# Final RMSNorm tail: splitting the per-row scaling and gain between the Scalar and GpSimd engines, with matching semaphores

A Trainium2 kernel in raw Bass, reviewed for correctness before it was run.

## The reference

~~~python
import math
import jax, jax.numpy as jnp
from jax import lax
import numpy as np
D_MODEL = 1024
BATCH = 1
SEQ = 512
DEPTH = 1
N_MIXERS = 4
N_HEADS_PER_MIXER = 4
N_HEADS_TOTAL = N_MIXERS * N_HEADS_PER_MIXER
HEAD_DIM = D_MODEL // N_HEADS_TOTAL
GROUP_W = N_HEADS_PER_MIXER * HEAD_DIM
MIX_WIDTH = N_MIXERS * GROUP_W
PROJ_W = 12 * GROUP_W + N_HEADS_PER_MIXER
DIL_PATTERNS = ((128, 1), (512, 4), (2048, 16))
DIFF_DIM = HEAD_DIM // 2
MOBA_BLOCK = 256
MOBA_TOPK = 3
Q_BLOCK = 128
N_BUCKETS = 32
MAX_DISTANCE = 2048
N_BIAS_HEADS = 3 * N_HEADS_PER_MIXER
N_GROUPS = 4
EXPERTS_PER_GROUP = 8
N_EXPERTS = N_GROUPS * EXPERTS_PER_GROUP
TOP_K_INNER = 2
D_EXPERT = D_MODEL // 4
RMS_EPS = 1e-6
NEG_INF = -1e30
kernel_name = "hybrid_dilated_diff_moba_fox_hmoe"
def rmsnorm(x, g):
    xf = x.astype(jnp.float32)
    y = xf * lax.rsqrt(jnp.mean(xf * xf, axis=-1, keepdims=True) + RMS_EPS)
    return (y * g.astype(jnp.float32)).astype(x.dtype)
def t5_bucket(dist):
    max_exact = N_BUCKETS // 2
    d = jnp.maximum(dist, 0)
    df = jnp.maximum(d, 1).astype(jnp.float32)
    large = max_exact + (jnp.log(df / max_exact) / math.log(MAX_DISTANCE / max_exact)
                         * (N_BUCKETS - max_exact)).astype(jnp.int32)
    large = jnp.minimum(large, N_BUCKETS - 1)
    return jnp.where(d < max_exact, d, large)
def _unblock(o):
    nb, B, H, Q, d = o.shape
    return o.transpose(1, 2, 0, 3, 4).reshape(B, H, nb * Q, d)
def dilated_attention(q, k, v, bias_h):
    B, H, S, hd = q.shape
    scale = hd ** -0.5
    def block(i):
        t0 = i * Q_BLOCK
        t = t0 + jnp.arange(Q_BLOCK)
        qb = lax.dynamic_slice_in_dim(q, t0, Q_BLOCK, axis=2)
        outs, lses = [], []
        for window, dil in DIL_PATTERNS:
            steps = jnp.arange(window // dil + 1)
            pos = t[:, None] - steps[None, :] * dil
            valid = pos >= 0
            idx = jnp.maximum(pos, 0)
            kg = k[:, :, idx]
            vg = v[:, :, idx]
            bias = bias_h[:, t5_bucket(steps * dil)]
            s = jnp.einsum('bhqd,bhqkd->bhqk', qb, kg).astype(jnp.float32) * scale + bias[None, :, None, :]
            s = jnp.where(valid, s, NEG_INF)
            m = jnp.max(s, axis=-1, keepdims=True)
            p = jnp.exp(s - m)
            l = jnp.sum(p, axis=-1, keepdims=True)
            outs.append(jnp.einsum('bhqk,bhqkd->bhqd', (p / l).astype(v.dtype), vg))
            lses.append(m + jnp.log(l))
        alpha = jax.nn.softmax(jnp.concatenate(lses, axis=-1), axis=-1)
        o = alpha[..., 0:1] * outs[0] + alpha[..., 1:2] * outs[1] + alpha[..., 2:3] * outs[2]
        return o.astype(v.dtype)
    return _unblock(lax.map(block, jnp.arange(S // Q_BLOCK)))
def diff_attention(q1, q2, k1, k2, v, lam, bias_h):
    B, H, S, dd = q1.shape
    scale = dd ** -0.5
    kpos = jnp.arange(S)
    def block(i):
        t0 = i * Q_BLOCK
        t = t0 + jnp.arange(Q_BLOCK)
        causal = kpos[None, :] <= t[:, None]
        bias = bias_h[:, t5_bucket(t[:, None] - kpos[None, :])]
        def probs(q, k):
            qb = lax.dynamic_slice_in_dim(q, t0, Q_BLOCK, axis=2)
            s = jnp.einsum('bhqd,bhkd->bhqk', qb, k).astype(jnp.float32) * scale + bias
            return jax.nn.softmax(jnp.where(causal, s, NEG_INF), axis=-1)
        w = probs(q1, k1) - lam * probs(q2, k2)
        return jnp.einsum('bhqk,bhkd->bhqd', w.astype(v.dtype), v)
    return _unblock(lax.map(block, jnp.arange(S // Q_BLOCK)))
def moba_attention(q, k, v, bias_h):
    B, H, S, hd = q.shape
    scale = hd ** -0.5
    n_blk = -(-S // MOBA_BLOCK)
    pad = n_blk * MOBA_BLOCK - S
    k_pad = jnp.pad(k, ((0, 0), (0, 0), (0, pad), (0, 0)))
    v_pad = jnp.pad(v, ((0, 0), (0, 0), (0, pad), (0, 0)))
    k_blocks = k_pad.reshape(B, H, n_blk, MOBA_BLOCK, hd)
    v_blocks = v_pad.reshape(B, H, n_blk, MOBA_BLOCK, hd)
    k_mean = jnp.mean(k_blocks.astype(jnp.float32), axis=3)
    n_sel = min(MOBA_TOPK, n_blk)
    n_past = n_sel * MOBA_BLOCK
    bi = jnp.arange(B)[:, None, None, None]
    hi = jnp.arange(H)[None, :, None, None]
    in_blk = jnp.arange(MOBA_BLOCK)
    blk_ids = jnp.arange(n_blk)
    def block(i):
        t0 = i * Q_BLOCK
        t = t0 + jnp.arange(Q_BLOCK)
        own = t0 // MOBA_BLOCK
        qb = lax.dynamic_slice_in_dim(q, t0, Q_BLOCK, axis=2)
        gate = jnp.einsum('bhqd,bhnd->bhqn', qb.astype(jnp.float32), k_mean)
        gate = jnp.where(blk_ids < own, gate, NEG_INF)
        _, sel = lax.top_k(gate, n_sel)
        ok = jnp.repeat(sel < own, MOBA_BLOCK, axis=-1)
        kg = k_blocks[bi, hi, sel].reshape(B, H, Q_BLOCK, n_past, hd)
        vg = v_blocks[bi, hi, sel].reshape(B, H, Q_BLOCK, n_past, hd)
        pos = (sel[..., None] * MOBA_BLOCK + in_blk).reshape(B, H, Q_BLOCK, n_past)
        s_sel = (jnp.einsum('bhqd,bhqnd->bhqn', qb, kg).astype(jnp.float32) * scale
                 + bias_h[hi, t5_bucket(t[:, None] - pos)])
        s_sel = jnp.where(ok, s_sel, NEG_INF)
        own_pos = own * MOBA_BLOCK + in_blk
        k_own = lax.dynamic_slice_in_dim(k_pad, own * MOBA_BLOCK, MOBA_BLOCK, axis=2)
        v_own = lax.dynamic_slice_in_dim(v_pad, own * MOBA_BLOCK, MOBA_BLOCK, axis=2)
        s_own = (jnp.einsum('bhqd,bhkd->bhqk', qb, k_own).astype(jnp.float32) * scale
                 + bias_h[:, t5_bucket(t[:, None] - own_pos[None, :])])
        s_own = jnp.where(own_pos[None, :] <= t[:, None], s_own, NEG_INF)
        p = jax.nn.softmax(jnp.concatenate([s_sel, s_own], axis=-1), axis=-1).astype(v.dtype)
        return (jnp.einsum('bhqn,bhqnd->bhqd', p[..., :n_past], vg)
                + jnp.einsum('bhqk,bhkd->bhqd', p[..., n_past:], v_own))
    return _unblock(lax.map(block, jnp.arange(S // Q_BLOCK)))
def forgetting_attention(q, k, v, log_f):
    B, H, S, hd = q.shape
    scale = hd ** -0.5
    c = jnp.cumsum(log_f, axis=-1)
    kpos = jnp.arange(S)
    def block(i):
        t0 = i * Q_BLOCK
        t = t0 + jnp.arange(Q_BLOCK)
        qb = lax.dynamic_slice_in_dim(q, t0, Q_BLOCK, axis=2)
        c_q = lax.dynamic_slice_in_dim(c, t0, Q_BLOCK, axis=2)
        s = (jnp.einsum('bhqd,bhkd->bhqk', qb, k).astype(jnp.float32) * scale
             + c_q[..., None] - c[:, :, None, :])
        s = jnp.where(kpos[None, :] <= t[:, None], s, NEG_INF)
        p = jax.nn.softmax(s, axis=-1).astype(v.dtype)
        return jnp.einsum('bhqk,bhkd->bhqd', p, v)
    return _unblock(lax.map(block, jnp.arange(S // Q_BLOCK)))
def hybrid_mixer(h, w_in, w_out, lam_q1, lam_k1, lam_q2, lam_k2, subln_g, b_forget, rel_bias, lambda_init):
    B, S, _ = h.shape
    H = N_HEADS_PER_MIXER
    proj = h @ w_in
    qa, ka, va, qb, kb, vb, qc, kc, vc, qd, kd, vd, zf = jnp.split(
        proj, [GROUP_W * i for i in range(1, 13)], axis=-1)
    def heads(t):
        return t.reshape(B, S, H, -1).transpose(0, 2, 1, 3)
    def diff_heads(t):
        t = t.reshape(B, S, H, 2, DIFF_DIM)
        return t[..., 0, :].transpose(0, 2, 1, 3), t[..., 1, :].transpose(0, 2, 1, 3)
    bias_h = rel_bias.T.astype(jnp.float32)
    o_a = dilated_attention(heads(qa), heads(ka), heads(va), bias_h[0:H])
    q1, q2 = diff_heads(qb)
    k1, k2 = diff_heads(kb)
    lam = (jnp.exp(jnp.sum(lam_q1.astype(jnp.float32) * lam_k1.astype(jnp.float32)))
           - jnp.exp(jnp.sum(lam_q2.astype(jnp.float32) * lam_k2.astype(jnp.float32))) + lambda_init)
    o_b = diff_attention(q1, q2, k1, k2, heads(vb), lam, bias_h[H:2 * H])
    o_b = rmsnorm(o_b, subln_g) * (1.0 - lambda_init)
    o_c = moba_attention(heads(qc), heads(kc), heads(vc), bias_h[2 * H:3 * H])
    log_f = jax.nn.log_sigmoid(zf.astype(jnp.float32) + b_forget.astype(jnp.float32)).transpose(0, 2, 1)
    o_d = forgetting_attention(heads(qd), heads(kd), heads(vd), log_f)
    o = jnp.concatenate([o_a.astype(h.dtype), o_b.astype(h.dtype),
                         o_c.astype(h.dtype), o_d.astype(h.dtype)], axis=1)
    o = o.transpose(0, 2, 1, 3).reshape(B, S, MIX_WIDTH)
    return o @ w_out
def hier_moe(h, w_group, b_group, w_expert, b_expert, w_gate, w_up, w_down):
    B, S, D = h.shape
    t = h.reshape(-1, D)
    n_tok = t.shape[0]
    g_logits = (t @ w_group).astype(jnp.float32) + b_group.astype(jnp.float32)
    g_prob = jax.nn.softmax(g_logits, axis=-1)
    g_idx = jnp.argmax(g_logits, axis=-1)
    g_w = jnp.take_along_axis(g_prob, g_idx[:, None], axis=-1)
    e_all = ((t @ w_expert).astype(jnp.float32).reshape(n_tok, N_GROUPS, EXPERTS_PER_GROUP)
             + b_expert.astype(jnp.float32))
    e_logits = jnp.take_along_axis(e_all, g_idx[:, None, None], axis=1)[:, 0]
    top_v, top_i = lax.top_k(e_logits, TOP_K_INNER)
    comb = g_w * jax.nn.softmax(top_v, axis=-1)
    expert_id = g_idx[:, None] * EXPERTS_PER_GROUP + top_i
    combine = jnp.sum(jax.nn.one_hot(expert_id, N_EXPERTS, dtype=jnp.float32) * comb[..., None], axis=1)
    combine = combine.astype(t.dtype)
    out = jnp.zeros_like(t)
    for e in range(N_EXPERTS):
        hid = jax.nn.silu(t @ w_gate[e]) * (t @ w_up[e])
        out = out + combine[:, e:e + 1] * (hid @ w_down[e])
    return out.reshape(B, S, D)
def setup_inputs(seed: int = 0) -> dict:
    key = jax.random.key(seed)
    ks = jax.random.split(key, 21)
    f32 = jnp.float32
    def nrm(k, shape, scale):
        return jax.random.normal(k, shape, f32) * scale
    return {
        "x": nrm(ks[0], (BATCH, SEQ, D_MODEL), 1.0),
        "rel_bias": nrm(ks[1], (N_BUCKETS, N_BIAS_HEADS), 0.5),
        "ln1": 1.0 + nrm(ks[2], (DEPTH, D_MODEL), 0.02),
        "w_in": nrm(ks[3], (DEPTH, D_MODEL, PROJ_W), D_MODEL ** -0.5),
        "w_out": nrm(ks[4], (DEPTH, MIX_WIDTH, D_MODEL), MIX_WIDTH ** -0.5),
        "lam_q1": nrm(ks[5], (DEPTH, DIFF_DIM), 0.1),
        "lam_k1": nrm(ks[6], (DEPTH, DIFF_DIM), 0.1),
        "lam_q2": nrm(ks[7], (DEPTH, DIFF_DIM), 0.1),
        "lam_k2": nrm(ks[8], (DEPTH, DIFF_DIM), 0.1),
        "subln_g": 1.0 + nrm(ks[9], (DEPTH, HEAD_DIM), 0.02),
        "b_forget": 2.0 + nrm(ks[10], (DEPTH, N_HEADS_PER_MIXER), 0.1),
        "ln2": 1.0 + nrm(ks[11], (DEPTH, D_MODEL), 0.02),
        "w_group": nrm(ks[12], (DEPTH, D_MODEL, N_GROUPS), D_MODEL ** -0.5),
        "b_group": nrm(ks[13], (DEPTH, N_GROUPS), 0.01),
        "w_expert": nrm(ks[14], (DEPTH, D_MODEL, N_EXPERTS), D_MODEL ** -0.5),
        "b_expert": nrm(ks[15], (DEPTH, N_GROUPS, EXPERTS_PER_GROUP), 0.01),
        "w_gate": nrm(ks[16], (DEPTH, N_EXPERTS, D_MODEL, D_EXPERT), D_MODEL ** -0.5),
        "w_up": nrm(ks[17], (DEPTH, N_EXPERTS, D_MODEL, D_EXPERT), D_MODEL ** -0.5),
        "w_down": nrm(ks[18], (DEPTH, N_EXPERTS, D_EXPERT, D_MODEL), D_EXPERT ** -0.5),
        "ln_f": 1.0 + nrm(ks[19], (D_MODEL,), 0.02),
    }
def reference(x, rel_bias, ln1, w_in, w_out, lam_q1, lam_k1, lam_q2, lam_k2, subln_g, b_forget,
              ln2, w_group, b_group, w_expert, b_expert, w_gate, w_up, w_down, ln_f):
    for l in range(DEPTH):
        lambda_init = 0.8 - 0.6 * math.exp(-0.3 * l)
        h = rmsnorm(x, ln1[l])
        x = x + hybrid_mixer(h, w_in[l], w_out[l], lam_q1[l], lam_k1[l], lam_q2[l], lam_k2[l],
                             subln_g[l], b_forget[l], rel_bias, lambda_init)
        h2 = rmsnorm(x, ln2[l])
        x = x + hier_moe(h2, w_group[l], b_group[l], w_expert[l], b_expert[l],
                         w_gate[l], w_up[l], w_down[l])
    return rmsnorm(x, ln_f)
_drawn_inputs = setup_inputs
def setup_inputs(seed=0):
    import zlib
    import numpy as np
    out = dict(_drawn_inputs(seed))
    spreads = {}
    factors = {'lam_q2': 4.813,
     'lam_k2': 5.969,
     'subln_g': 3.496,
     'b_forget': 25.424,
     'b_group': 27.539,
     'b_expert': 7.411,
     'ln_f': 8.024,
     'ln2': 2.823}
    for name, (base, spread) in spreads.items():
        noise = np.random.default_rng([zlib.crc32(name.encode()), seed]).standard_normal(out[name].shape)
        drawn = base * np.exp(spread * noise) if base else spread * noise
        out[name] = __import__('jax').numpy.asarray(drawn.astype(out[name].dtype))
    for name, factor in factors.items():
        out[name] = (out[name] * factor).astype(out[name].dtype)
    return out
~~~

## The kernel before

This version passed the check below.

Parts that the change does not touch are left out, as marked.

~~~python
import math
from contextlib import ExitStack
import concourse.bass as bass
from concourse import mybir
ALU = mybir.AluOpType
ACT = mybir.ActivationFunctionType
AX = mybir.AxisListType
F32 = mybir.dt.float32
BF16 = mybir.dt.bfloat16
U32 = mybir.dt.uint32
I32 = mybir.dt.int32
P = 128
S = 512
D = 1024
NT = S // P
KC = D // P
HD = 64
H = 4
GW = H * HD
A, B, C, F = range(4)
BUCKETS = 32
SPAN = S + P - 1
NEG = -1e30
EPS = 1e-6
LAMBDA_INIT = 0.8 - 0.6 * math.exp(-0.3 * 0)
NG, EPG = 4, 8
E = NG * EPG
FE = D // 4
FT = FE // P
PLACE = 64.0
EMPTY = 4096.0
CAP = 64
PAIRS = E // 2
SLOT = KC * GW
NSLOT = 12
EARLY = (4, 5)
# ... lines 37 to 106 left out
def uses(plan, kinds):
    at, first = 0, {}
    for item in plan:
        if item[0] in kinds:
            key = item[:3] if item[0] in ("proj", "out") else item
            if key not in first:
                first[key] = at
                at += kinds[item[0]]
    return first, at
def hybrid_layer(nc, x, rel_bias, ln1, w_in, w_out, lam_q1, lam_k1, lam_q2, lam_k2, subln_g, b_forget,
# ... lines 117 to 119 left out
    P_AT, P_N = uses(plan, {"table": 2, "proj": 1, "cb": 1, "out": 1, "route": 1,
                            "rank": 1, "slot": 1, "count": 1})
    T_AT, T_N = uses(plan, {"hT": 2, "turn": 1, "oT": 2, "h2T": 2})
    units = [(n // 16, (n // 4) % 4, n % 4) for n in range(16 * 4)]
    t_of, parts = {}, []
    for n, (m, i, h) in enumerate(units):
        for s in range(2 if m == B else 1):
            t_of[(n, s)] = len(parts)
            parts.append((n, s))
    with ExitStack() as ctx:
        def sb(name, shape, dt=F32):
            return ctx.enter_context(nc.sbuf_tensor(name, shape, dt))
        def sem(name):
            return ctx.enter_context(nc.semaphore(name))
        bank = {b: ctx.enter_context(nc.psum_tensor(f"bank_{b}", [P, 512], F32))
# ... lines 135 to 143 left out
        hT = sb("hT", [P, KC, S])
        xo = sb("xo", [P, NT, D])
        qk = sb("qk", [P, 2, 4, S])
        vv = sb("vv", [P, 2, NT, GW])
# ... lines 148 to 169 left out
        ms = sb("ms", [P, 4, NT])
        rs = sb("rs", [P, 3, NT])
        negmax = sb("negmax", [P, len(parts)])
        lsum = sb("lsum", [P, len(parts)])
# ... lines 174 to 211 left out
        gain2 = sqh[:, 0:KC]
        lnfb = gb[:, 0, 2:4, :].rearrange("p a b -> p (a b)")
        yrow = hrow
        gate_act, hid, hidT = (sc[:, z, :].rearrange("p (j f) -> p j f", j=2) for z in range(3))
# ... lines 216 to 218 left out
        ybuf = ring[:, 0:4, :].rearrange("p a b -> p (a b)").rearrange("p (i k n) -> p i k n", i=NT, k=2)
        orow = ring[:, 4:6, :].rearrange("p a b -> p (a b)").rearrange("p (i n) -> p i n", i=NT)
        dense_act = qk[:, 0, 0:2, :]
        dense_hid = qk[:, 0, 2:4, :]
        table_d = nc.dram_tensor("table_scratch", (12, SPAN), F32, kind="Internal").ap()
        h2_d = nc.dram_tensor("h2_scratch", (S, D), F32, kind="Internal").ap()
        y_d = nc.dram_tensor("y_scratch", (2 * S, D), F32, kind="Internal").ap()
        s_xin = [sem(f"s_xin{i}") for i in range(NT)]
        s_tabin, s_ln1b, s_small, s_ln2b, s_lnfb = map(sem, ("s_tabin", "s_ln1b", "s_small", "s_ln2b", "s_lnfb"))
        s_win = [sem(f"s_win{i}") for i in range(12)]
        s_wout = [sem(f"s_wout{i}") for i in range(4)]
        s_strip = [sem(f"s_strip{m}") for m in range(3)]
        s_xres = [sem(f"s_xres{i}") for i in range(2)]
        s_tabout = sem("s_tabout")
        s_h2out = [sem(f"s_h2out{i}") for i in range(NT)]
        s_const, s_pool = sem("s_const"), sem("s_pool")
        s_zraw = sem("s_zraw")
        N_SMALL = 11
        s_sq, s_hrow = sem("s_sq"), sem("s_hrow")
        s_pfull, s_pempty = sem("s_pfull"), sem("s_pempty")
        s_tfull, s_tempty = sem("s_tfull"), sem("s_tempty")
        s_score, s_biased, s_exp, s_mix = map(sem, ("s_score", "s_biased", "s_exp", "s_mix"))
        s_pv, s_onorm = sem("s_pv"), sem("s_onorm")
        s_lam, s_lamexp = sem("s_lam"), sem("s_lamexp")
        s_zin, s_zabs, s_zexp, s_zln, s_lf = map(sem, ("s_zin", "s_zabs", "s_zexp", "s_zln", "s_lf"))
        s_x2, s_sq2, s_h2 = map(sem, ("s_x2", "s_sq2", "s_h2"))
        s_pick, s_gexp, s_spread, s_idx, s_dest, s_crowd = map(
            sem, ("s_pick", "s_gexp", "s_spread", "s_idx", "s_dest", "s_crowd"))
        s_top = sem("s_top")
        s_zeros, s_yzero, s_xzero = map(sem, ("s_zeros", "s_yzero", "s_xzero"))
        s_dve = sem("s_dve")
        s_rs1, s_rs2, s_rs3, s_osq, s_ors, s_root = map(sem, ("s_rs1", "s_rs2", "s_rs3", "s_osq", "s_ors", "s_root"))
        s_scaled = sem("s_scaled")
        s_spare = [sem(f"s_spare{z}") for z in range(2)]
        s_dh2, s_dturn, s_dhT = map(sem, ("s_dh2", "s_dturn", "s_dhT"))
        s_wgu = [sem(f"s_wgu{b}") for b in range(4)]
        s_wdn = [sem(f"s_wdn{b}") for b in range(4)]
        s_xg = [sem(f"s_xg{b}") for b in range(2)]
        s_yst = [sem(f"s_yst{b}") for b in range(2)]
        s_mt, s_mx, s_gu, s_silu, s_hid, s_turned, s_hidT, s_down, s_yd, s_ya = map(
            sem, ("s_mt", "s_mx", "s_gu", "s_silu", "s_hid", "s_turned", "s_hidT", "s_down", "s_yd", "s_ya"))
        s_dw, s_dgu, s_dsilu, s_dhid, s_dy, s_dacc, s_dcur = map(
            sem, ("s_dw", "s_dgu", "s_dsilu", "s_dhid", "s_dy", "s_dacc", "s_dcur"))
        s_yg = [sem(f"s_yg{n}") for n in range(2 * NT)]
        s_sum, s_sq3, s_orow, s_out = map(sem, ("s_sum", "s_sq3", "s_orow", "s_out"))
        def landed(eng, item, n=1):
            eng.wait_ge(s_pempty, P_AT[item] + n)
        def turned(eng, item, n=1):
            eng.wait_ge(s_tempty, T_AT[item] + n)
        win_d = w_in[0].rearrange("(p c) n -> p c n", c=KC)
        wout_d = w_out[0].rearrange("(c p) n -> p c n", p=P)
        def expert_chunks(e, b):
            s = 3 * b
            wide = lambda t: ring[:, t, :].rearrange("p (c f) -> p c f", c=KC)
            return ((wide(s), w_gate[0, bass.ds(e, 1)].rearrange("e (p c) f -> p (e c) f", c=KC)),
                    (wide(s + 1), w_up[0, bass.ds(e, 1)].rearrange("e (p c) f -> p (e c) f", c=KC)),
                    (ring[:, s + 2, :].rearrange("p (a n) -> p a n", a=FT),
# ... lines 276 to 290 left out
        def pair_before(it, j):
            return (it, 0) if j else (it - 1, 1)
        def strip(m):
            return bass.AP(table_d.tensor, m * H * SPAN, [[1, P], [SPAN, H], [1, S]])
# ... lines 295 to 302 left out
        def _(sp):
            for i in range(NT):
                sp.dma_start(xo[:, i, :], x[0, i * P:(i + 1) * P, :]).then_inc(s_xin[i], 16)
                if i == 0:
                    sp.dma_start(lnb[:], ln1.to_broadcast([P, D])).then_inc(s_ln1b, 16)
            for g in range(12):
                wide = g == 11
                sp.dma_start(fv if wide else ring[:, g, :].rearrange("p (c n) -> p c n", c=KC),
                             win_d[:, :, g * GW:(g + 1) * GW + H * wide]).then_inc(s_win[g], 16)
                if g == 2:
# ... lines 313 to 338 left out
            sp.wait_ge(s_biased, t_of[(16 * F - 1, 0)] + 1)
            sp.dma_start(lnfb, ln_f.rearrange("(a n) -> a n", a=1).to_broadcast([P, D])).then_inc(s_lnfb, 16)
            for i in range(2):
                sp.dma_start(xres[:, i], x[0, i * P:(i + 1) * P, :]).then_inc(s_xres[i], 16)
# ... lines 343 to 374 left out
                pair_gate_up(it + 1, 0, 2 * it + 1)
                pair_down(it, 1)
            last_it = E // 4 - 1
            pair_gate_up(last_it, 1, 2 * last_it)
            pair_down(last_it, 0)
            pair_down(last_it, 1)
            sp.wait_ge(s_crowd, 1)
            sp.wait_ge(s_down, PAIRS)
            with sp.register("sp_crowd") as r:
                sp.reg_load(r, crowd[0:1, 0:1])
                with sp.If(sp.snap(r) > CAP):
                    sp.dma_start(h2rows, h2_d.rearrange("(i p) n -> p i n", p=P)).then_inc(s_dh2, 16)
                    with sp.Fori(0, E, 1) as e:
                        sp.wait_ge(s_dcur, e + 1)
                        for dst, src in expert_chunks(e, 0):
                            sp.dma_start(dst, src).then_inc(s_dw, 16)
                    sp.wait_ge(s_dacc, 2 * NT * E)
            for j in range(2):
                sp.wait_ge(s_yst[j], 16 * (PAIRS // 2))
            for i in range(NT):
                for k in range(2):
                    r0 = k * S + i * P
                    sp.dma_start(ybuf[:, i, k], y_d[r0:r0 + P, :]).then_inc(s_yg[2 * i + k], 16)
            for i in range(NT):
                sp.wait_ge(s_orow, i + 1)
                sp.dma_start(out[0, i * P:(i + 1) * P, :], orow[:, i, :]).then_inc(s_out, 16)
            sp.wait_ge(s_out, 16 * NT)
        @block.gpsimd
        def _(pool):
            for tile, value in blank:
                pool.memset(tile[:], value).then_inc(s_pool, 1)
            pool.iota(iota_e[:], [[1, E]], base=0, channel_multiplier=0,
                      allow_small_or_imprecise_dtypes=True).then_inc(s_const, 1)
            pool.iota(iota_p[:], [[1, E]], base=-int(PLACE), channel_multiplier=0,
                      allow_small_or_imprecise_dtypes=True).then_inc(s_const, 1)
            pool.iota(iota_s[:], [[1, CAP]], base=1, channel_multiplier=0,
                      allow_small_or_imprecise_dtypes=True).then_inc(s_const, 1)
            pool.iota(token[:, :, 0], [[0, NT]], base=0, channel_multiplier=1,
                      allow_small_or_imprecise_dtypes=True).then_inc(s_const, 1)
            pool.memset(token[:, :, 1], 1.0).then_inc(s_const, 1)
            pool.wait_ge(s_pool, len(blank))
            for tile, op, fill, base, step, cm in (
                    (ident, ALU.not_equal, 1.0, 0, -1, 1),
                    (upto, ALU.is_ge, 0.0, 0, 1, -1), (before, ALU.is_gt, 0.0, 0, 1, -1),
                    (future, ALU.is_ge, NEG, P - 1, -1, -1)):
                pool.affine_select(out=tile[:], in_=tile[:], compare_op=op, fill=fill, base=base,
                                   pattern=[[step, tile.shape[1]]], channel_multiplier=cm).then_inc(s_const, 1)
            roots = [0]
            def inverse_root(dst, src, scale):
                n = src.shape[1]
                tmp = rtmp[:, roots[0], 0:n]
                roots[0] += 1
                pool.tensor_scalar(tmp, src, scale, EPS, ALU.mult, ALU.add).then_inc(s_root, 1)
                pool.wait_ge(s_root, roots[0])
                return pool.tensor_tensor(dst, tmp, power[:, 0:n], ALU.pow)
            for item in plan:
                kind = item[0]
                if kind == "ln1":
                    i = item[1]
                    pool.wait_ge(s_sq, i + 1)
                    inverse_root(rs[:, 0, i:i + 1], ms[:, 0, i:i + 1], 1.0).then_inc(s_rs1, 1)
                    if i == NT - 1:
                        pool.memset(zeros, 0.0).then_inc(s_zeros, 1)
                elif kind == "ln2":
                    i = item[1]
                    pool.wait_ge(s_sq2, i + 1)
                    inverse_root(rs[:, 1, i:i + 1], ms[:, 1, i:i + 1], 1.0).then_inc(s_rs2, 1)
                elif kind == "onorm" and item[1] // 4 == B:
                    pool.wait_ge(s_osq, item[1] - 4 * B + 1)
# ... lines 444 to 446 left out
            def gather(pair):
                pool.indirect_dma_start(out=xg[:, pair % 2], out_offset=None, in_=h2_d[:, :],
                                        in_offset=bass.IndirectOffsetOnAxis(ap=idx[:, pair:pair + 1], axis=0),
                                        bounds_check=S - 1, oob_is_err=False).then_inc(s_xg[pair % 2], 16)
            pool.wait_ge(s_xzero, 1)
            pool.wait_ge(s_idx, 1)
            for i in range(NT):
                pool.wait_ge(s_h2out[i], 16)
            gather(0)
            gather(1)
            pool.wait_ge(s_dest, 1)
            pool.wait_ge(s_yzero, 16)
            for pair in range(PAIRS + 1):
                if pair + 2 < PAIRS:
                    pool.wait_ge(s_mt, 2 * pair + 2)
                    gather(pair + 2)
                if pair:
                    y = pair - 1
                    pool.wait_ge(s_yd, y + 1)
                    pool.wait_ge(s_ya, y + 1)
                    pool.indirect_dma_start(out=y_d[:, :], in_=yrow[:, y % 2, :], in_offset=None,
                                            out_offset=bass.IndirectOffsetOnAxis(ap=dest[:, y:y + 1], axis=0),
                                            bounds_check=2 * S - 1, oob_is_err=False).then_inc(s_yst[y % 2], 16)
            for i in range(NT):
                pool.wait_ge(s_sq3, i + 1)
                inverse_root(rs[:, 2, i:i + 1], ms[:, 2, i:i + 1], 1.0).then_inc(s_rs3, 1)
                if i < NT - 1:
                    pool.wait_ge(s_rs3, i + 1)
                    pool.wait_ge(s_lnfb, 16)
                    pool.tensor_scalar(orow[:, i, :], xo[:, i, :], rs[:, 2, i:i + 1], None, ALU.mult).then_inc(s_scaled, 1)
                    pool.wait_ge(s_scaled, i + 1)
                    pool.tensor_tensor(orow[:, i, :], orow[:, i, :], lnfb, ALU.mult).then_inc(s_orow, 1)
        @block.scalar
        def _(act):
            act.dma_start(onehot_rows, bucket_rows).then_inc(s_tabin, 16)
            act.dma_start(relb[0:BUCKETS, :], rel_bias).then_inc(s_tabin, 16)
            act.dma_start(relb[BUCKETS:BUCKETS + 2, :], bias_cols).then_inc(s_tabin, 16)
            def copy_out(k, dst, src):
                act.wait_ge(s_tfull, k + 1)
                act.activation(dst, src, ACT.Copy).then_inc(s_tempty, 1)
            act.wait_ge(s_pool, len(blank))
            act.activation(lcur[:, 0:1], power[:, 0:1], ACT.Square)
            for item in plan:
                kind = item[0]
                if item == ("proj", A, 0, 0):
                    for z, v in enumerate((lam_q1, lam_k1, lam_q2, lam_k2)):
                        act.dma_start(lamv[:, z, :], v.to_broadcast([P, HD // 2])).then_inc(s_small, 16)
                    act.dma_start(subg[:], subln_g.to_broadcast([P, HD])).then_inc(s_small, 16)
                    act.dma_start(bf[:], b_forget.to_broadcast([P, H])).then_inc(s_small, 16)
                    act.dma_start(wr[:, :, 0:NG], w_group[0].rearrange("(c p) n -> p c n", p=P)).then_inc(s_small, 16)
                    act.dma_start(wr[:, :, NG:], w_expert[0].rearrange("(c p) n -> p c n", p=P)).then_inc(s_small, 16)
                    act.dma_start(gain2, ln2[0].rearrange("(c p) -> p c", p=P),
                                  allow_slow_non_contiguous=True).then_inc(s_small, 16)
                    act.dma_start(rb[:, 0:NG], b_group.to_broadcast([P, NG])).then_inc(s_small, 16)
                    act.dma_start(rb[:, NG:], b_expert[0:1].rearrange("a g e -> a (g e)").to_broadcast([P, E])).then_inc(s_small, 16)
                if kind == "ln1":
                    i = item[1]
                    act.wait_ge(s_xin[i], 16)
                    if i:
                        act.wait_ge(s_sq, i)
                    act.activation(junk[:], xo[:, i, :], ACT.Square, scale=1.0 / 32,
                                   accum_out=ms[:, 0, i:i + 1]).then_inc(s_sq, 1)
                elif kind in ("hT", "h2T"):
# ... lines 510 to 512 left out
                    for z in range(2):
                        k = T_AT[item] + z
                        dst = hT[:, 4 * z:4 * z + 4, i * P:(i + 1) * P] if kind == "hT" else x2T[:, i % 2, 4 * z:4 * z + 4, :]
                        copy_out(k, dst, tbank[k % 2][:].rearrange("p (c t) -> p c t", c=4))
                elif kind == "score":
# ... lines 518 to 521 left out
                    m, i, h = units[n]
                    for s in range(2 if m == B else 1):
                        t = t_of[(n, s)]
                        e = sc[:, t % 4, 0:(i + 1) * P]
                        act.wait_ge(s_biased, t + 1)
                        act.activation(e, e, ACT.Exp, bias=negmax[:, t:t + 1], scale=-1.0,
                                       accum_out=lsum[:, t:t + 1]).then_inc(s_exp, 1)
                elif kind == "turn":
# ... lines 530 to 535 left out
                elif kind == "z":
                    act.wait_ge(s_zin, 1)
                    act.activation(zt[:, 1, :], zt[:, 0, :], ACT.Abs).then_inc(s_zabs, 1)
                    act.wait_ge(s_zabs, 1)
                    act.activation(zt[:, 2, :], zt[:, 1, :], ACT.Exp, scale=-1.0).then_inc(s_zexp, 1)
                    act.wait_ge(s_zexp, 1)
                    act.activation(zt[:, 3, :], zt[:, 2, :], ACT.Ln, bias=1.0).then_inc(s_zln, 1)
# ... lines 543 to 549 left out
                elif kind == "ln2":
# ... lines 551 to 554 left out
                    if i:
                        act.wait_ge(s_sq2, i)
                    act.activation(junk[:], xo[:, i, :], ACT.Square, scale=1.0 / 32,
                                   accum_out=ms[:, 1, i:i + 1]).then_inc(s_sq2, 1)
                elif kind == "weights":
                    i = item[1]
                    act.wait_ge(s_top, i + 1)
                    act.activation(gexp[:, i, :], logit[:, i, 0:NG], ACT.Exp, bias=picks[:, i, 3:4],
                                   accum_out=gsc[:, i, 0:1]).then_inc(s_gexp, 1)
                    act.activation(gsc[:, i, 1:2], picks[:, i, 1:2], ACT.Exp, scale=-1.0,
                                   bias=picks[:, i, 2:3]).then_inc(s_gexp, 1)
            def rows_to_chunks(q, j):
                for z in range(2):
                    act.wait_ge(s_mt, 2 * q + (z + 1))
                    act.activation(xgT[:, 8 * j + 4 * z:8 * j + 4 * z + 4, :],
                                   tbank[z][:].rearrange("p (c t) -> p c t", c=4), ACT.Copy).then_inc(s_mx, 1)
            def rows_out(it, j, first=False):
                q = 2 * it + j
                act.wait_ge(s_down, q + 1)
                if not first:
                    act.wait_ge(s_yst[j], 16 * it)
                act.activation(yrow[:, j, 512:1024], (pbank, obank)[j][1][:], ACT.Copy).then_inc(s_ya, 1)
            def pair_steps(it, j, before_first=False, last=False):
                q = 2 * it + j
# ... lines 579 to 592 left out
                    pair_steps(it, j)
            last_it = E // 4 - 1
            pair_steps(last_it, 0)
            pair_steps(last_it, 1, last=True)
            rows_out(last_it, 1)
            act.wait_ge(s_crowd, 1)
            with act.register("act_crowd") as r:
                act.reg_load(r, crowd[0:1, 0:1])
                with act.If(act.snap(r) > CAP):
                    for n in range(2 * NT):
                        i, z = divmod(n, 2)
                        act.wait_ge(s_dturn, n + 1)
                        act.activation(hT[:, 4 * z:4 * z + 4, i * P:(i + 1) * P],
                                       tbank[z][:].rearrange("p (c t) -> p c t", c=4), ACT.Copy).then_inc(s_dhT, 1)
                    with act.Fori(0, E, 1) as e:
                        for a in range(FT):
                            act.wait_ge(s_dgu, FT * e + (a + 1))
                            act.activation(dense_act[:, a, :], pbank[0][:], ACT.Silu).then_inc(s_dsilu, 1)
            for i in range(NT):
                act.wait_ge(s_sum, 2 * i + 2)
                if i:
                    act.wait_ge(s_sq3, i)
                act.activation(junk[:], xo[:, i, :], ACT.Square, scale=1.0 / 32,
                               accum_out=ms[:, 2, i:i + 1]).then_inc(s_sq3, 1)
        @block.tensor
        def _(pe):
            def open_p(k):
                if k >= 2:
                    pe.wait_ge(s_pempty, k - 1)
                return pbank[k % 2]
            def open_t(k):
                if k >= 2:
                    pe.wait_ge(s_tempty, k - 1)
                return tbank[k % 2]
            def turn8(item, src):
                for z in range(2):
                    k = T_AT[item] + z
                    t = open_t(k)
                    for c in range(4):
                        last = pe.transpose(t[:, c * P:(c + 1) * P], src[:, (4 * z + c) * P:(4 * z + c + 1) * P], ident[:])
                    last.then_inc(s_tfull, 1)
            for item in plan:
                kind = item[0]
                if kind == "table":
                    pe.wait_ge(s_const, 9)
                    pe.wait_ge(s_tabin, 48)
                    k = P_AT[item]
                    for z, (a, b) in enumerate(((0, 512), (512, SPAN))):
                        pe.matmul(open_p(k + z)[0:12, 0:b - a], relb[:], onehot_rows[:, a:b],
# ... lines 642 to 646 left out
                elif kind == "proj":
# ... lines 648 to 654 left out
                    w = ring[:, chunk, :].rearrange("p (c n) -> p c n", c=KC)
                    o = pbank[k % 2] if step else open_p(k)
                    if g < 4:
                        last = pe.matmul(o[:], w[:, step, (g % 2) * P:(g % 2 + 1) * P], hT[:, step, :],
                                         start=(step == 0), stop=(step == KC - 1))
                    elif m == F:
                        last = pe.matmul(o[:, 0:GW + H], hT[:, step, (g - 4) * P:(g - 3) * P], fv[:, step, :],
                                         start=(step == 0), stop=(step == KC - 1))
                    else:
                        i, c0 = divmod(2 * step, KC)
                        t0 = (2 * (g - 4) + i) * P
# ... lines 666 to 678 left out
                elif kind == "score" and (units[item[1]][0] == B or item[1] % 2 == 0):
# ... lines 680 to 686 left out
                    if t >= 2:
                        pe.wait_ge(s_biased, t)
                    kd = HD // 2 if m == B else HD
                    for z in range(2):
                        r0 = (h % 2) * HD + z * kd if m == B else z * HD
                        q = qk[r0:r0 + kd, m % 2, h // 2, i * P:(i + 1) * P]
                        k = qk[r0:r0 + kd, m % 2, 2 + h // 2, 0:nk]
# ... lines 694 to 700 left out
                elif kind == "turn":
# ... lines 702 to 705 left out
                    if m == B:
                        pe.wait_ge(s_mix, n - 16 * B + 1)
                    else:
                        pe.wait_ge(s_exp, t + 1)
                    o = open_t(k)
# ... lines 711 to 713 left out
                elif kind == "pv":
# ... lines 715 to 717 left out
                    if h == 0:
                        if n // 4 >= 2:
                            pe.wait_ge(s_onorm, n // 4 - 1)
                        landed(pe, ("proj", m, 4 + (i if m == F else i // 2)))
                    o = obank[(n // 4) % 2]
                    for b in range(i + 1):
# ... lines 724 to 726 left out
                elif kind == "oT":
                    i = item[1]
                    pe.wait_ge(s_onorm, 4 * F + i + 1)
                    turn8(item, xo[:, i, :])
                elif kind == "out":
                    i, z, c = item[1:]
                    k = P_AT[item[:3]]
                    if z == 0 and c % 4 == 0:
                        turned(pe, ("oT", i), 1 + c // 4)
                        if i == 0 and c == 0:
                            for j in range(4):
                                pe.wait_ge(s_wout[j], 16)
                    o = pbank[k % 2] if c else open_p(k)
                    last = pe.matmul(o[:], oT[:, c, :], wout[:, c, z * 512:(z + 1) * 512],
                                     start=(c == 0), stop=(c == KC - 1))
                    if c == KC - 1:
                        last.then_inc(s_pfull, 1)
                elif kind == "h2T":
                    i = item[1]
                    landed(pe, ("out", i, 1))
                    turn8(item, xo[:, i, :])
                elif kind == "route":
                    i = item[1]
# ... lines 750 to 756 left out
                elif kind in ("rank", "count"):
                    i = item[1] if kind == "rank" else NT
                    o = open_p(P_AT[item])
                    for z in range(min(i, NT - 1) + 1):
                        pe.wait_ge(s_pick, z + 1)
                        own = kind == "rank" and z == i
                        last = pe.matmul(o[:, 0:E], before[:] if own else upto[:, P:2 * P], mem[:, z, :],
                                         start=(z == 0), stop=(z == min(i, NT - 1)))
                    last.then_inc(s_pfull, 1)
# ... lines 766 to 782 left out
            def gate_up_products(it, j, first=False, early=False):
                q = 2 * it + j
                wide = [(2 * j + z + 2 * first) % 4 for z in range(2)]
                for z, b in enumerate(wide):
                    if early:
                        pe.wait_ge(s_spare[z], 32)
                    else:
                        pe.wait_ge(s_wgu[b], 32 * it + (32 if first or j == 1 else 0))
                if not first:
                    pe.wait_ge(s_hidT, 2 * it + (j - 1))
                for c in range(KC):
                    if c == 0:
                        pe.wait_ge(s_mx, 2 * q + (2 if early else 1))
                    elif c == KC // 2 and not early:
                        pe.wait_ge(s_mx, 2 * q + 2)
# ... lines 798 to 897 left out
        def _(dve):
# ... lines 899 to 937 left out
            for item in plan:
# ... lines 939 to 943 left out
                elif kind == "ln1":
# ... lines 945 to 950 left out
                    dve.wait_ge(s_xin[i], 16)
                    normalise(hrow[:, i % 2, :], xo[:, i, :], rs[:, 0, i:i + 1]).then_inc(s_hrow, 1)
                elif kind == "proj" and item[3] == KC - 1:
                    m, g = item[1:3]
# ... lines 955 to 982 left out
                elif kind == "cb":
                    h = item[1]
                    if h == 0:
                        dve.wait_ge(s_biased, t_of[(16 * C - 1, 1)] + 1)
                    dve.tensor_scalar(gb[:, 1, h, :], take(P_AT[item])[:], -1.0, None, ALU.mult).then_inc(s_pempty, 1)
                elif kind == "score":
                    n = item[1]
# ... lines 990 to 1027 left out
                elif kind == "onorm":
# ... lines 1029 to 1035 left out
                    if m != B:
                        link(dve.reciprocal(linv[:, t:t + H], lsum[:, t:t + H]))
                        dve.tensor_tensor(dst, o, wide(linv[:, t:t + H]), ALU.mult).then_inc(s_onorm, 1)
                    else:
                        l1 = linv[:, t:t + 2 * H].rearrange("p (h s) -> p h s", s=2)[:, :, 0]
                        dve.tensor_tensor(dst, o, wide(l1), ALU.mult).then_inc(s_onorm, 1)
# ... lines 1042 to 1049 left out
                elif kind == "out" and item[3] == KC - 1:
                    i, z = item[1:3]
                    dve.wait_ge(s_xres[i % 2], 16 * (i // 2 + 1))
                    o = take(P_AT[item[:3]])
                    dve.tensor_tensor(xo[:, i, z * 512:(z + 1) * 512], o[:], xres[:, i % 2, z * 512:(z + 1) * 512],
                                      ALU.add).then_inc(s_pempty, 1)
                elif kind == "norm2":
# ... lines 1057 to 1061 left out
                    dve.wait_ge(s_rs2, i + 1)
                    normalise(hrow[:, i % 2, :], xo[:, i, :], rs[:, 1, i:i + 1]).then_inc(s_h2, 1)
                elif kind == "route":
                    i = item[1]
                    dve.wait_ge(s_rs2, i + 1)
                    o = take(P_AT[item])
                    dve.scalar_tensor_tensor(out=logit[:, i, :], in0=o[:, 0:NG + E], scalar=rs[:, 1, i:i + 1],
                                             in1=rb[:], op0=ALU.mult, op1=ALU.add).then_inc(s_pempty, 1)
                    landed(dve, item)
                elif kind == "pick":
                    i = item[1]
                    g, e = logit[:, i, 0:NG], logit[:, i, NG:]
                    top, v1, v2 = pick[:, 3, 8:9], picks[:, i, 1:2], picks[:, i, 2:3]
                    first_max(g, NG, top, None, i)
                    link(dve.tensor_scalar(pick[:, 3, 0:NG], pick[:, 2, 0:NG], picks[:, i, 0:1], NEG,
                                           ALU.not_equal, ALU.mult))
# ... lines 1078 to 1084 left out
                    dve.tensor_tensor(mem[:, i, :], oh[:, i, 0, :], oh[:, i, 1, :], ALU.add).then_inc(s_pick, 1)
                    link(dve.tensor_scalar(token[:, i, 2:3], picks[:, i, 0:1], PLACE, None, ALU.add))
                    dve.tensor_scalar(picks[:, i, 3:4], top, -1.0, None, ALU.mult).then_inc(s_top, 1)
                elif kind == "rank":
                    i = item[1]
# ... lines 1090 to 1108 left out
                elif kind == "slots":
# ... lines 1110 to 1112 left out
                    link(dve.scalar_tensor_tensor(out=slotn[:, 0, :], in0=taken, scalar=-EMPTY, in1=row,
                                                  op0=ALU.mult, op1=ALU.add))
                    dve.tensor_scalar(idx[:], slotn[:, 0, :], EMPTY, None, ALU.add).then_inc(s_idx, 1)
                    lower = upto[:, CAP - 1:CAP]
                    link(dve.scalar_tensor_tensor(out=slotn[:, 1, :], in0=second, scalar=lower, in1=iota_e[:, 1::2],
                                                  op0=ALU.add, op1=ALU.is_equal))
                    link(dve.scalar_tensor_tensor(out=slotn[:, 2, :], in0=slotn[:, 1, :], scalar=float(S),
                                                  in1=slotn[:, 0, :], op0=ALU.mult, op1=ALU.add))
                    dve.tensor_scalar(dest[:], slotn[:, 2, :], EMPTY, None, ALU.add).then_inc(s_dest, 1)
                elif kind == "count":
                    o = take(P_AT[item])
# ... lines 1124 to 1158 left out
            with dve.register("dve_crowd") as r:
                dve.reg_load(r, crowd[0:1, 0:1])
                with dve.If(dve.snap(r) > CAP):
                    with dve.Fori(0, E, 1) as e:
                        dve.tensor_copy(lcur[:], late[:, :, bass.ds(e, 1)].rearrange("p i e -> p (i e)")).then_inc(s_dcur, 1)
                        dve.wait_ge(s_dcur, e + 1)
                        for a in range(FT):
                            dve.wait_ge(s_dsilu, FT * e + (a + 1))
                            dve.tensor_tensor(dense_hid[:, a, :], dense_act[:, a, :], pbank[1][:], ALU.mult).then_inc(s_dhid, 1)
                        for i in range(NT):
                            for half in range(2):
                                dve.wait_ge(s_dy, 2 * NT * e + (2 * i + half + 1))
                                x2 = xo[:, i, half * 512:(half + 1) * 512]
                                dve.scalar_tensor_tensor(out=x2, in0=obank[half][:], scalar=lcur[:, i:i + 1], in1=x2,
                                                         op0=ALU.mult, op1=ALU.add).then_inc(s_dacc, 1)
                        dve.wait_ge(s_dacc, 2 * NT * e + 2 * NT)
            dve.wait_ge(s_lnfb, 16)
            for i in range(NT):
                for k in range(2):
                    dve.wait_ge(s_yg[2 * i + k], 16)
                    dve.scalar_tensor_tensor(out=xo[:, i, :], in0=ybuf[:, i, k, :], scalar=comb[:, i, k:k + 1],
                                             in1=xo[:, i, :], op0=ALU.mult, op1=ALU.add).then_inc(s_sum, 1)
                    dve.wait_ge(s_sum, 2 * i + k + 1)
            dve.wait_ge(s_rs3, NT)
            dve.scalar_tensor_tensor(out=orow[:, NT - 1, :], in0=xo[:, NT - 1, :], scalar=rs[:, 2, NT - 1:NT],
                                     in1=lnfb, op0=ALU.mult, op1=ALU.mult).then_inc(s_orow, 1)
def bucket_tables():
    import numpy as np
    dist = S - 1 - np.arange(SPAN)
    d = np.maximum(dist, 0)
    exact = BUCKETS // 2
    large = exact + (np.log(np.maximum(d, 1) / exact) / math.log(2048 / exact) * (BUCKETS - exact)).astype(np.int32)
    bucket = np.where(d < exact, d, np.minimum(large, BUCKETS - 1))
    rows = np.zeros((BUCKETS + 2, SPAN), np.float32)
    past = dist >= 0
    rows[bucket[past], np.nonzero(past)[0]] = 1.0
    held = sum(((d % dil == 0) & (d <= window)).astype(int) for window, dil in ((128, 1), (512, 4), (2048, 16)))
    rows[BUCKETS, past] = np.where(held > 0, np.log(np.maximum(held, 1)), NEG)[past]
    rows[BUCKETS + 1, ~past] = NEG
    cols = np.zeros((2, 12), np.float32)
    cols[0, 0:H] = 1.0
    cols[1, :] = 1.0
    return rows, cols
_INS = ["x", "rel_bias", "ln1", "w_in", "w_out", "lam_q1", "lam_k1", "lam_q2", "lam_k2", "subln_g", "b_forget",
        "ln2", "w_group", "b_group", "w_expert", "b_expert", "w_gate", "w_up", "w_down", "ln_f"]
def kernel(**inputs):
    import numpy as _np
    import concourse.bacc as _bacc
    from concourse import mybir as _mybir
    from concourse.bass_utils import run_bass_kernel_spmd as _run
# ... lines 1209 to 1212 left out
    for name, a in host.items():
        arrays[f"in_{name}_dram"] = a
        args.append(nc.dram_tensor(f"in_{name}_dram", a.shape, _mybir.dt.from_np(a.dtype), kind="ExternalInput").ap())
    args.append(nc.dram_tensor("out_0_dram", (1, S, D), F32, kind="ExternalOutput").ap())
# ... lines 1217 to 1220 left out
~~~

## The change

The last normalisation of rows 0 to 2 ran entirely on GpSimd: inverse root, scale by `rs`, then multiply by `lnfb`. The change hands the scale to the Scalar engine as a `Copy` activation with a per-partition `scale`, one row behind its sum of squares, so GpSimd keeps only the inverse root and the gain. Row 3 stays fused on the Vector engine and gets its own semaphore, because its completion is no longer ordered after the GpSimd rows.

~~~diff
--- before.py
+++ after.py
@@ -247,9 +247,9 @@
         s_top = sem("s_top")
         s_zeros, s_yzero, s_xzero = map(sem, ("s_zeros", "s_yzero", "s_xzero"))
         s_dve = sem("s_dve")
         s_rs1, s_rs2, s_rs3, s_osq, s_ors, s_root = map(sem, ("s_rs1", "s_rs2", "s_rs3", "s_osq", "s_ors", "s_root"))
-        s_scaled = sem("s_scaled")
+        s_scaled, s_orow_last = sem("s_scaled"), sem("s_orow_last")
         s_spare = [sem(f"s_spare{z}") for z in range(2)]
         s_dh2, s_dturn, s_dhT = map(sem, ("s_dh2", "s_dturn", "s_dhT"))
         s_wgu = [sem(f"s_wgu{b}") for b in range(4)]
         s_wdn = [sem(f"s_wdn{b}") for b in range(4)]
@@ -395,9 +395,12 @@
                 for k in range(2):
                     r0 = k * S + i * P
                     sp.dma_start(ybuf[:, i, k], y_d[r0:r0 + P, :]).then_inc(s_yg[2 * i + k], 16)
             for i in range(NT):
-                sp.wait_ge(s_orow, i + 1)
+                if i < NT - 1:
+                    sp.wait_ge(s_orow, i + 1)
+                else:
+                    sp.wait_ge(s_orow_last, 1)
                 sp.dma_start(out[0, i * P:(i + 1) * P, :], orow[:, i, :]).then_inc(s_out, 16)
             sp.wait_ge(s_out, 16 * NT)
         @block.gpsimd
         def _(pool):
@@ -469,14 +472,13 @@
                                             bounds_check=2 * S - 1, oob_is_err=False).then_inc(s_yst[y % 2], 16)
             for i in range(NT):
                 pool.wait_ge(s_sq3, i + 1)
                 inverse_root(rs[:, 2, i:i + 1], ms[:, 2, i:i + 1], 1.0).then_inc(s_rs3, 1)
-                if i < NT - 1:
-                    pool.wait_ge(s_rs3, i + 1)
-                    pool.wait_ge(s_lnfb, 16)
-                    pool.tensor_scalar(orow[:, i, :], xo[:, i, :], rs[:, 2, i:i + 1], None, ALU.mult).then_inc(s_scaled, 1)
-                    pool.wait_ge(s_scaled, i + 1)
-                    pool.tensor_tensor(orow[:, i, :], orow[:, i, :], lnfb, ALU.mult).then_inc(s_orow, 1)
+                if i:
+                    if i == 1:
+                        pool.wait_ge(s_lnfb, 16)
+                    pool.wait_ge(s_scaled, i)
+                    pool.tensor_tensor(orow[:, i - 1, :], orow[:, i - 1, :], lnfb, ALU.mult).then_inc(s_orow, 1)
         @block.scalar
         def _(act):
             act.dma_start(onehot_rows, bucket_rows).then_inc(s_tabin, 16)
             act.dma_start(relb[0:BUCKETS, :], rel_bias).then_inc(s_tabin, 16)
@@ -613,8 +615,11 @@
                 if i:
                     act.wait_ge(s_sq3, i)
                 act.activation(junk[:], xo[:, i, :], ACT.Square, scale=1.0 / 32,
                                accum_out=ms[:, 2, i:i + 1]).then_inc(s_sq3, 1)
+                if i:
+                    act.wait_ge(s_rs3, i)
+                    act.activation(orow[:, i - 1, :], xo[:, i - 1, :], ACT.Copy, scale=rs[:, 2, i - 1:i]).then_inc(s_scaled, 1)
         @block.tensor
         def _(pe):
             def open_p(k):
                 if k >= 2:
@@ -1180,9 +1185,9 @@
                                              in1=xo[:, i, :], op0=ALU.mult, op1=ALU.add).then_inc(s_sum, 1)
                     dve.wait_ge(s_sum, 2 * i + k + 1)
             dve.wait_ge(s_rs3, NT)
             dve.scalar_tensor_tensor(out=orow[:, NT - 1, :], in0=xo[:, NT - 1, :], scalar=rs[:, 2, NT - 1:NT],
-                                     in1=lnfb, op0=ALU.mult, op1=ALU.mult).then_inc(s_orow, 1)
+                                     in1=lnfb, op0=ALU.mult, op1=ALU.mult).then_inc(s_orow_last, 1)
 def bucket_tables():
     import numpy as np
     dist = S - 1 - np.arange(SPAN)
     d = np.maximum(dist, 0)
~~~

## The check

The check is the build for the chip, then a run in the instruction-level simulator with its race detector on. The run must end, and the outputs must be finite and agree with the reference within bounds. The ways it can end:

A. it passes
B. a data race: two accesses to the same memory (SBUF, PSUM or DRAM) that nothing orders, a PSUM bank conflict among them
C. a semaphore race: a wait that different increments can meet, or an increment or clear that is not ordered with a wait and can change what the wait sees
D. deadlock or hang: instructions wait on each other for ever, whether the build finds the cycle, the simulator stops, or the run times out
E. NaN or inf turns up in an output or on the way
F. wrong values: finite, but they differ from the reference by more than the check allows
G. a read of memory that was never written or still holds another tile's data, or an access out of bounds
H. the build refuses the kernel: no space, an operand or instruction that the hardware rules do not allow, or a check of the builder such as low-precision accumulation
I. the chip stops the program with an error

## The review, before the run

**Deadlock between Scalar and GpSimd (NT = 4).** Both loops now wait on each other, so each trip needs tracing.
- Trip 0: Scalar takes `s_sq3` to 1 and GpSimd takes `s_rs3` to 1.
- Trip 1: Scalar issues its Square first (`s_sq3` = 2), then `act.wait_ge(s_rs3, 1)` is already met, and Copy of row 0 makes `s_scaled` 1. GpSimd passes `s_sq3` >= 2, makes `s_rs3` 2, passes `pool.wait_ge(s_scaled, 1)`, and `s_orow` becomes 1.
- Trips 2 and 3 repeat this. The end values are `s_sq3` 4, `s_rs3` 4, `s_scaled` 3 and `s_orow` 3.
- Scalar's wait in trip i needs only the root from GpSimd's trip i-1. That root precedes GpSimd's wait for `s_scaled`, so no cycle exists.

**Semaphore counts and owners.**
- `s_orow` now has one incrementer, GpSimd, with three increments. SP waits for 1, 2 and 3 under `if i < NT - 1`.
- Row 3 uses `s_orow_last`, with one increment from Vector and one wait for 1.
- The split is needed here as long as SP waits for 3 and nothing orders Vector's increment after GpSimd's third. Vector starts row 3 at `s_rs3` >= 4, and GpSimd's gain on row 2 now comes after that root. A shared `s_orow` could have been met by either engine.
- `s_scaled` changes owner completely: only Scalar increments it and only GpSimd waits. Its old waits began at 1, so no hidden earlier use is plausible.
- `s_rs3` gains Scalar as a waiter but keeps one incrementer. Consecutive increments are separated by `s_root` waits, the same pattern as `s_rs1` and `s_rs2`.
- About 126 semaphores are declared in the visible list, against 256 on the core. One more is harmless.

**`orow` in the ring.**
- `orow` is `ring[:, 4:6, :]`, which held expert weights. Scalar is now its first writer for rows 0 to 2.
- Before Copy, Scalar has passed `s_sum`. Vector reaches that only after `s_yg`, whose loads SP issues after `sp.wait_ge(s_down, PAIRS)`.
- All weight reads by the TensorEngine are therefore ordered first. GpSimd previously inherited this same chain through Scalar's `s_sq3`.
- `ybuf` occupies slots 0 to 3 and does not overlap. The dense fallback reloads `expert_chunks(e, 0)`, slots 0 to 2, and loads `h2rows`, slots 3 and 4; SP waits for `s_dacc` there before it issues the `ybuf` loads, so `orow` is written only after it.
- Each row then goes Scalar, `s_scaled`, GpSimd in place, `s_orow`, SP. Vector writes the disjoint row 3.

**Other operands.**
- `xo[:, i-1, :]` is complete: trip i waits for `s_sum` >= 2i + 2, and later sums touch other rows.
- `rs[:, 2, i-1:i]` is guarded by `act.wait_ge(s_rs3, i)`. Dropping GpSimd's own `s_rs3` wait is safe because GpSimd no longer reads `rs` there.
- `lnfb` needs only one GpSimd wait, at `i == 1`, before its first use. Vector keeps its own wait.
- `junk` still has `act.wait_ge(s_sq3, i)` between successive Squares, and Copy does not write it.
- `rtmp` indices are unchanged, with one root per row.

**Legality and numerics.**
- The least trusted place is `ACT.Copy` with `scale=rs[:, 2, i - 1:i]`. The visible Copies all use the default scale.
- The Trainium skill, page "ScalarE: Activation LUTs", describes scale as an immediate or a per-partition pointer operand, and lists copy as filler in every table set. The fp32 `[128, 1]` column fits that form and bias stays at its default. A special builder rule for Copy is the remaining risk.
- The arithmetic is still x times the root times the gain in fp32, so values should differ by rounding at most.
- Shapes are `[128, 1024]` on both sides.

Chances: A 88%, B 3%, C 2%, D 1%, E 0.5%, F 2%, G 0.5%, H 2.5%, I 0.5%.

Forecast: A

## The result

The version passed the check.

## An earlier try

An earlier version of this change failed with a semaphore race:

~~~text
SemaphoreRace: SP (I-265) waits for semaphore $222 s_orow >= 3, which can be met by Pool (I-513) (incremented it to 3) and also by DVE (I-4166) (incremented it to 4): on hardware the wait may pass after either.
~~~

From that version to this one:

~~~diff
--- before.py
+++ after.py
@@ -242,19 +242,19 @@
         s_lam, s_lamexp = sem("s_lam"), sem("s_lamexp")
         s_zin, s_zabs, s_zexp, s_zln, s_lf = map(sem, ("s_zin", "s_zabs", "s_zexp", "s_zln", "s_lf"))
         s_x2, s_sq2, s_h2 = map(sem, ("s_x2", "s_sq2", "s_h2"))
         s_pick, s_gexp, s_spread, s_idx, s_dest, s_crowd = map(
             sem, ("s_pick", "s_gexp", "s_spread", "s_idx", "s_dest", "s_crowd"))
         s_top = sem("s_top")
         s_zeros, s_yzero, s_xzero = map(sem, ("s_zeros", "s_yzero", "s_xzero"))
         s_dve = sem("s_dve")
         s_rs1, s_rs2, s_rs3, s_osq, s_ors, s_root = map(sem, ("s_rs1", "s_rs2", "s_rs3", "s_osq", "s_ors", "s_root"))
-        s_scaled = sem("s_scaled")
+        s_scaled, s_orow_last = sem("s_scaled"), sem("s_orow_last")
         s_spare = [sem(f"s_spare{z}") for z in range(2)]
         s_dh2, s_dturn, s_dhT = map(sem, ("s_dh2", "s_dturn", "s_dhT"))
         s_wgu = [sem(f"s_wgu{b}") for b in range(4)]
         s_wdn = [sem(f"s_wdn{b}") for b in range(4)]
         s_xg = [sem(f"s_xg{b}") for b in range(2)]
         s_yst = [sem(f"s_yst{b}") for b in range(2)]
         s_mt, s_mx, s_gu, s_silu, s_hid, s_turned, s_hidT, s_down, s_yd, s_ya = map(
             sem, ("s_mt", "s_mx", "s_gu", "s_silu", "s_hid", "s_turned", "s_hidT", "s_down", "s_yd", "s_ya"))
         s_dw, s_dgu, s_dsilu, s_dhid, s_dy, s_dacc, s_dcur = map(
@@ -390,19 +390,22 @@
                             sp.dma_start(dst, src).then_inc(s_dw, 16)
                     sp.wait_ge(s_dacc, 2 * NT * E)
             for j in range(2):
                 sp.wait_ge(s_yst[j], 16 * (PAIRS // 2))
             for i in range(NT):
                 for k in range(2):
                     r0 = k * S + i * P
                     sp.dma_start(ybuf[:, i, k], y_d[r0:r0 + P, :]).then_inc(s_yg[2 * i + k], 16)
             for i in range(NT):
-                sp.wait_ge(s_orow, i + 1)
+                if i < NT - 1:
+                    sp.wait_ge(s_orow, i + 1)
+                else:
+                    sp.wait_ge(s_orow_last, 1)
                 sp.dma_start(out[0, i * P:(i + 1) * P, :], orow[:, i, :]).then_inc(s_out, 16)
             sp.wait_ge(s_out, 16 * NT)
         @block.gpsimd
         def _(pool):
             for tile, value in blank:
                 pool.memset(tile[:], value).then_inc(s_pool, 1)
             pool.iota(iota_e[:], [[1, E]], base=0, channel_multiplier=0,
                       allow_small_or_imprecise_dtypes=True).then_inc(s_const, 1)
             pool.iota(iota_p[:], [[1, E]], base=-int(PLACE), channel_multiplier=0,
@@ -1177,19 +1180,19 @@
             dve.wait_ge(s_lnfb, 16)
             for i in range(NT):
                 for k in range(2):
                     dve.wait_ge(s_yg[2 * i + k], 16)
                     dve.scalar_tensor_tensor(out=xo[:, i, :], in0=ybuf[:, i, k, :], scalar=comb[:, i, k:k + 1],
                                              in1=xo[:, i, :], op0=ALU.mult, op1=ALU.add).then_inc(s_sum, 1)
                     dve.wait_ge(s_sum, 2 * i + k + 1)
             dve.wait_ge(s_rs3, NT)
             dve.scalar_tensor_tensor(out=orow[:, NT - 1, :], in0=xo[:, NT - 1, :], scalar=rs[:, 2, NT - 1:NT],
-                                     in1=lnfb, op0=ALU.mult, op1=ALU.mult).then_inc(s_orow, 1)
+                                     in1=lnfb, op0=ALU.mult, op1=ALU.mult).then_inc(s_orow_last, 1)
 def bucket_tables():
     import numpy as np
     dist = S - 1 - np.arange(SPAN)
     d = np.maximum(dist, 0)
     exact = BUCKETS // 2
     large = exact + (np.log(np.maximum(d, 1) / exact) / math.log(2048 / exact) * (BUCKETS - exact)).astype(np.int32)
     bucket = np.where(d < exact, d, np.minimum(large, BUCKETS - 1))
     rows = np.zeros((BUCKETS + 2, SPAN), np.float32)
     past = dist >= 0
~~~

## Which parts matter

Each of these was run through the same check:

- the change without its part at lines 399 to 399 (from `sp.wait_ge(s_orow, i + 1)`) of the kernel before: deadlocked ("DeadlockException: Deadlock detected! / simulate(): machine quiescent with 5 timeline(s) still parked — deadlock: /   core 0 I-267: parked on SemWait { wait: SyncWait { sync_type: semaphore, id: 223, ant_name: Some("s_orow"), wait_mode: sem_ge_imm, wait_value: Some(4), wait_reg: None }, receive_overhead_ns: 0 }")
- the change without its part at lines 473 to 478 (from `if i < NT - 1:`) of the kernel before: failed with a data race ("RaceCondition: Single-core race (core 0) / WRITE(ring) without proper synchronization with prior op WRITE(ring) which is Pool instruction #80, but this WRITE is only synchronized with Pool instructions through #79. / Prior Instruction I-497 :  PL TensorScalarPtr wait:S[s_lnfb]>=16 out=[dt.float32@ring_set+8192:[[24608, 128], [1, 1024]]] in=[dt.float32@xo_set:[[4096, 128], [1, 1024]], dt.float32@rs_set+8:[[12, 128], [1, 1]]] op0=AluOpType.mult reverse0=False op1=AluOpType.bypass reverse1=False apply_transpose=False is_tensor_scalar_addr=False is_scalar_te")

## Why

**The last row's own semaphore.** This is the riskiest place, and the earlier try decides it. That try let Vector finish row 3 with `then_inc(s_orow, 1)` beside GpSimd's increments. It failed with a semaphore race: SP's wait for `s_orow >= 3` "can be met by Pool (I-513) (incremented it to 3) and also by DVE (I-4166) (incremented it to 4)".

The cause is a move in program order. In the version before, GpSimd issued the gain on row 2 in trip 2, ahead of trip 3's root. Vector begins row 3 only after `dve.wait_ge(s_rs3, NT)`, so its increment came behind GpSimd's third.

After the change the gain on row 2 stands in trip 3, after `inverse_root(...).then_inc(s_rs3, 1)`. Vector can start once that root is done, and nothing orders its increment against GpSimd's third. A shared count of 3 could then be two GpSimd rows plus Vector's row. `s_orow_last` removes this: `s_orow` has GpSimd alone (three increments), and `s_orow_last` has Vector alone (one).

**SP's waits must follow the split.** The run without the change at line 399 kept `sp.wait_ge(s_orow, i + 1)`. In code order, GpSimd increments `s_orow` in trips 1, 2 and 3, and Vector's final instruction increments `s_orow_last`. SP's output loop asks for 4 in its trip i = 3. No instruction supplies the fourth increment, and the run deadlocked with I-267 parked on `s_orow`, `wait_value: Some(4)`. That is a missing increment, not a cycle.

**One writer per stage of `orow`.** Scalar writes row i-1 with `act.activation(orow[:, i - 1, :], ...).then_inc(s_scaled, 1)`. GpSimd then passes `pool.wait_ge(s_scaled, i)` and multiplies in place.

The run without the GpSimd part kept the old `pool.tensor_scalar(orow[:, i, :], ...)` beside Scalar's Copy. It failed with two unordered writes of `ring`. The printed prior op, I-497, reads one element per partition at `rs_set+8`, with a row step of 12 elements. That is `rs[:, 2, 0:1]`, so it is the old scale of row 0. The later write is cut off in the message. Scalar's Copy fits, since it waits for `s_rs3` and not for that scale.

**Scalar and GpSimd do not wait in a circle.** In trip i, Scalar issues the Square (`s_sq3` to i + 1) before it waits for `s_rs3 >= i`. GpSimd raised `s_rs3` to i in trip i-1. GpSimd waits for `s_scaled` only after its own root of trip i. Had Scalar waited for the root of its own trip before issuing the Square, the two would lock. That variant was not run.

**Inputs of the Copy.** `act.wait_ge(s_sum, 2 * i + 2)` covers both additions into every row up to i, so `xo[:, i - 1, :]` is final. `act.wait_ge(s_rs3, i)` covers `rs[:, 2, i - 1:i]`. GpSimd waits once for `s_lnfb`, before its first gain.

**Reuse of the ring.** Scalar reaches its first write of `orow` only after `s_sum`. Vector reaches `s_sum` after the loads counted by `s_yg`, which SP issues after `sp.wait_ge(s_down, PAIRS)`. The expert weights in slots 4 and 5 are no longer needed by then.

**Not settled.** No run leaves out Scalar's Copy, the single `s_lnfb` wait or the dropped `s_rs3` wait on its own. Nothing shown measures whether the change saves time.

## On a chip

Nothing shown ran on a chip. The page "ScalarE: Activation LUTs" describes a per-partition pointer scale and lists copy in every table set, which supports the new instruction there; its exact rounding and any gain in speed remain open. The order of engines rests on semaphores in the code rather than on simulated timing.

## The review in hindsight

The forecast was right. The step that decided it is the note on `s_orow`: "Vector starts row 3 at `s_rs3` >= 4, and GpSimd's gain on row 2 now comes after that root. A shared `s_orow` could have been met by either engine." The earlier try failed in that way, with Pool and DVE both able to meet the wait for 3. The count of three increments against SP's waits for 1, 2 and 3 also holds. The run with SP's old wait parked at 4.

The trip-by-trip trace of `s_sq3`, `s_rs3` and `s_scaled` closed the deadlock question correctly. The doubt about `ACT.Copy` with a pointer `scale` was fair, because no visible Copy used one; the pass shows that the build and the simulator accept it.

One weak step is "About 126 semaphores are declared in the visible list, against 256 on the core." It compares a count with the limit. The tool gives `s_orow` the id 223, so either the ids do not start at 0 or more are declared than are visible, and the room left may be smaller than the review implies. The conclusion that one more is harmless still stood.

## What to carry to other kernels

When work is moved later in one engine's program, list every increment that used to come before a signal another engine waits for. If two engines increment one semaphore and that order is lost, an intermediate wait can be met by either, even though the total is unchanged. Give each engine its own semaphore and change the waiter in the same edit, since a wait for the old total will never be met. When a write moves to another engine, remove the old write too, or the two can race.
